# A change to a kernel

A Trainium2 kernel in raw Bass. Each change is traced through the code before it is run; then its result is given, and at the end why.

## The inputs

From the reference program:

~~~python
D_MODEL = 1024
BATCH = 1
SEQ = 512
DEPTH = 1
NORM_EPS = 1e-6
N_MOD = 6
RW_HEADS = 8
RW_HEAD_DIM = 64
RW_WIDTH = RW_HEADS * RW_HEAD_DIM
RW_DECAY_LORA = 64
RW_AAA_LORA = 64
RW_GATE_LORA = 128
RW_GN_EPS = 64e-5
RW_COLS = 3 * RW_WIDTH + RW_DECAY_LORA + RW_AAA_LORA + RW_GATE_LORA
NSA_HEADS = 8
NSA_KV_GROUPS = 2
NSA_HPG = NSA_HEADS // NSA_KV_GROUPS
NSA_HEAD_DIM = 64
NSA_WIDTH = NSA_HEADS * NSA_HEAD_DIM
NSA_KV_WIDTH = NSA_KV_GROUPS * NSA_HEAD_DIM
NSA_N_BRANCH = 3
NSA_COLS = NSA_WIDTH + 6 * NSA_KV_WIDTH + NSA_N_BRANCH * NSA_HEADS
CMP_LEN = 32
CMP_STRIDE = 16
CMP_RATIO = CMP_LEN // CMP_STRIDE
CMP_HIDDEN = 256
SEL_BLK = 64
SEL_RATIO = SEL_BLK // CMP_STRIDE
SEL_TOPN = 16
WINDOW = 512
Q_BLK = 128
ROPE_THETA = 10000.0
MASK_NEG = -1e30
SEL_FORCE = 1e9
N_BRANCHES = 2
MERGE_COLS = N_BRANCHES * D_MODEL
IN_COLS = RW_COLS + NSA_COLS + MERGE_COLS
N_EXPERT_GROUPS = 4
EXPERTS_PER_GROUP = 8
N_EXPERTS = N_EXPERT_GROUPS * EXPERTS_PER_GROUP
~~~

The reference program's inputs, by name, type and shape:

~~~text
x: float32 [1, 512, 1024]
c: float32 [1, 1024]
w_ada: float32 [1, 1024, 6144]
b_ada: float32 [1, 6144]
norm_mix_g: float32 [1, 1024]
w_in: float32 [1, 1024, 5144]
rwkv_mu: float32 [1, 1792]
rwkv_w0: float32 [1, 512]
rwkv_w2: float32 [1, 64, 512]
rwkv_a0: float32 [1, 512]
rwkv_a2: float32 [1, 64, 512]
rwkv_g2: float32 [1, 128, 512]
rwkv_kk: float32 [1, 512]
rwkv_ka: float32 [1, 512]
rwkv_rk: float32 [1, 8, 64]
rwkv_ln_w: float32 [1, 512]
rwkv_ln_b: float32 [1, 512]
cmp_pe_k: float32 [1, 32, 64]
cmp_w1_k: float32 [1, 2048, 256]
cmp_w2_k: float32 [1, 256, 64]
cmp_pe_v: float32 [1, 32, 64]
cmp_w1_v: float32 [1, 2048, 256]
cmp_w2_v: float32 [1, 256, 64]
p_rwkv: float32 [1, 512, 1024]
p_nsa: float32 [1, 512, 1024]
w_out: float32 [1, 1024, 1024]
norm_ffn_g: float32 [1, 1024]
w_router_grp: float32 [1, 1024, 4]
b_router_grp: float32 [1, 4]
w_router_exp: float32 [1, 1024, 32]
b_router_exp: float32 [1, 32]
moe_w_gate: float32 [1, 32, 1024, 512]
moe_w_up: float32 [1, 32, 1024, 512]
moe_w_down: float32 [1, 32, 512, 1024]
norm_final_g: float32 [1024]
~~~

## The kernel

This version passes the check below. Parts that the changes do not touch are left out, as marked.

~~~python
from contextlib import ExitStack
import numpy as np
import concourse.bass as bass
from concourse import mybir
P = 128
D = 1024
T = 512
NT = T // P
KD = D // P
RW = 512
HEADS = 8
HD = 64
CT = RW // P
RW_COLS = 3 * RW + 64 + 64 + 128
ZT_TILES = RW_COLS // P
# ... lines 16 to 19 left out
E = 32
EG = 8
NG = 4
EH = 512
HALF = P // 2
NPAIR = E // 2
OVER = 2 * T // HALF - 1
NBLK = NPAIR + OVER
R = 9
# ... lines 29 to 35 left out
I32 = mybir.dt.int32
# ... lines 37 to 40 left out
def constants():
# ... lines 42 to 59 left out
    half = HD // 2
# ... lines 61 to 68 left out
    seen = np.concatenate([end, [T]])[None, :] <= np.arange(T)[:, None]
# ... lines 70 to 78 left out
    parts["tile_down"] = np.broadcast_to(NT - np.tile(np.arange(NT), 2), (P, 2 * NT))
    parts["entry_down"] = np.broadcast_to(2 * NT - np.arange(2 * NT), (P, 2 * NT))
    late = lambda k: 2 if k == "headspread" else 1 if k.startswith("lvl") else 0
    at, cols, n, common = {}, [], 0, 0
# ... lines 83 to 125 left out
def build(nc, A, out):
# ... lines 127 to 131 left out
    total, arrived, fills, turn_of = [0] * R, [], [0] * R, []
# ... lines 133 to 139 left out
    with ExitStack() as top:
        stage_sems = []
        def sem(name):
            stage_sems.append(nc.alloc_semaphore(name))
            return stage_sems[-1]
# ... lines 145 to 148 left out
        def alloc(ctx, name, shape, dt=F32):
            return ctx.enter_context(nc.sbuf_tensor(name, shape, dt))
# ... lines 151 to 159 left out
        ps = top.enter_context(nc.psum_tensor("ps", [P, 8, 512], F32))
# ... lines 161 to 163 left out
        y_dram = nc.dram_tensor("y_dram", [2 * T, D], F32).ap()
        def C(name):
            a, b = at[name]
            return cst[:, a:b]
        unit_in = [nc.alloc_semaphore(f"unit_in{s}") for s in range(R)]
        unit_free = [nc.alloc_semaphore(f"unit_free{s}") for s in range(R)]
        s_const = sem("s_const")
        s_part = [sem(f"s_part{n}") for n in range(2 * FRONT)]
# ... lines 172 to 175 left out
        def need(eng, name):
            n = index[name]
            eng.wait_ge(unit_in[where[n]], arrived[n])
        def give_back(eng, name):
            eng.sem_inc(unit_free[where[index[name]]], 1)
        def load_units(eng, first, last):
            for n in range(first, last):
                if turn_of[n]:
                    eng.wait_ge(unit_free[where[n]], turn_of[n])
# ... lines 185 to 194 left out
        class Chain:
            def __init__(self, eng, s):
                self.eng, self.s, self.n = eng, s, 0
            def __call__(self, ins):
                self.n += 1
                ins.then_inc(self.s, 1)
                self.eng.wait_ge(self.s, self.n)
        mixers = top.enter_context(ExitStack())
        zrT = alloc(mixers, "zrT", [P, ZT_TILES, T])
# ... lines 204 to 241 left out
        vrep = alloc(stage1, "vrep", [P, 512])
# ... lines 243 to 261 left out
        rT, kT_, vT = zrT[:, 0:4, :], zrT[:, 4:8, :], zrT[:, 8:12, :]
        DK = -float(np.exp(-0.5))
        def chunks(ap):
            return ap.rearrange("p (c t) -> p c t", c=NT)
        s_c, s_h, s_small = sem("s_c"), sem("s_h"), sem("s_small")
        s_csig, s_dve, s_bf, s_par, s_parT = sem("s_csig"), sem("s_dve"), sem("s_bf"), sem("s_par"), sem("s_parT")
        s_acc, s_modp, s_mod, s_zp, s_ze, s_zbz, s_shift = (sem(f"s_{x}") for x in
# ... lines 269 to 274 stand in the diff
            sem(f"w_{n}") for n in "ld th kk sq ss lp e rk use b A rn pool job jobA jobD".split())
        junk1 = ps[:, 6:8, :].rearrange("p b n -> p (b n)")
        s_ak, s_pk, s_csil = sem("s_ak"), sem("s_pk"), sem("s_csil")
        acc1 = early[:, 0:2 * D]
        x_sq, x_ms, x_rt, x_rs, x_sc, x_T, x_ev, s_u1 = (sem(f"x_{n}") for n in "sq ms rt rs sc T ev u1".split())
        xss, xms, xrt, xrs = (n1s[:, n, :] for n in range(4))
        ztiles = [("T", f"zr{t // 4}", t, P * (t % 4)) for t in range(ZT_TILES)]
        ztiles += [("q", "q", i, 0) for i in range(NT)]
        ztiles += [("T", "kcvc", ZT_TILES + t, P * t) for t in range(2)]
# ... lines 284 to 309 left out
        with nc.Block() as block:
# ... lines 311 to 328 left out
            def _(pool):
# ... lines 330 to 335 left out
                row = 0
                for name in ("rwkv_mu", "rwkv_w0", "rwkv_a0", "rwkv_kk", "rwkv_ka"):
                    v = A[name].rearrange("a (t p) -> (a t) p", p=P)
                    pool.dma_start(parr[row:row + v.shape[0], :], v).then_inc(s_par, 16)
# ... lines 340 to 356 left out
                pool.memset(vrep[:, :], 0.0).then_inc(c_v0, 1)
                pool.memset(kcT[:, :], 0.0).then_inc(c_v0, 1)
                pool.memset(zb[:, :, 0:1], 0.0).then_inc(s_zbz, 1)
# ... lines 360 to 365 stand in the diff
                    pool.wait_ge(w_rk, c + 1)
                    link(pool.tensor_tensor(av[:, :], kkn[:, c, :], av[:, :], ALU.mult))
                    pool.wait_ge(w_e, 3 * (c + 1))
                    pool.wait_ge(w_A, c + 1)
                    pool.tensor_tensor(bt[:, c, :], av[:, :], eis[c % 2][:, :], ALU.mult).then_inc(w_b, 1)
                for i in range(NT):
                    pool.wait_ge(s_ze, 21 + i)
                    for b in range(2):
                        k = kv[:, i, 256 * b:256 * b + 128].rearrange("p (h d) -> p h d", d=32)
                        kh = kv[:, i, 256 * b:256 * b + 128].rearrange("p (g c d) -> p g c d", c=2, d=32)
                        t, s_ = (rope_k[:, x_, :].rearrange("p (h d) -> p h d", d=32) for x_ in range(2))
# ... lines 377 to 386 left out
                for n in range(2):
# ... lines 388 to 394 left out
                    pool.sem_inc(c_blk, 1)
                pool.wait_ge(c_ld, 96)
            @block.scalar
            def _(act):
# ... lines 399 to 419 left out
                for n, (kind, _, i, _) in enumerate(ztiles):
# ... lines 421 to 457 left out
                    if n == 13:
                        act.wait_ge(s_shift, 13)
                        act.activation(zrT[0:HD, 12, :], zrT[0:HD, 12, :], ACT.Tanh).then_inc(w_th, 1)
                    if n == 14:
                        act.wait_ge(s_shift, 14)
                        act.activation(zrT[:, 13, :], zrT[:, 13, :], ACT.Sigmoid).then_inc(w_th, 1)
# ... lines 464 to 494 left out
                for n in range(2):
                    act.wait_ge(c_g1, n + 1)
                    act.activation(h2, h1, ACT.Tanh, scale=float(np.sqrt(2 / np.pi))).then_inc(c_th, 1)
            @block.vector
            def _(dve):
# ... lines 500 to 502 left out
                dve.sem_inc(s_csil, 1)
                def ada(u):
# ... lines 505 to 513 left out
                    dve.sem_inc(s_acc, 1)
                for k in range(KD):
# ... lines 516 to 524 left out
                    if k == 1:
# ... lines 526 to 528 left out
                        dve.reciprocal(xrs, xrt).then_inc(x_rs, 1)
                dve.wait_ge(s_ak, KD)
                dve.sem_inc(s_acc, 4)
# ... lines 532 to 539 left out
                dve.sem_inc(s_mod, 4)
# ... lines 541 to 546 left out
                def scan_and_key(c):
# ... lines 548 to 557 left out
                    dve.sem_inc(w_lp, 1)
# ... lines 559 to 577 left out
                def compressed_hidden(k, c):
# ... lines 579 to 585 left out
                    dve.sem_inc(w_jobD, 1)
                    dve.wait_ge(c_th, 2 + c)
                    if c == 0:
                        dve.scalar_tensor_tensor(hidk[:, :, :, :].rearrange("p t g n -> p (t g n)"), h2, 1.0, hx, ALU.add,
                                                 ALU.mult).then_inc(c_h, 1)
# ... lines 591 to 596 stand in the diff
                            dve.tensor_copy(hidv[:, t, :, :, 0:NCMP], h3v[:, t, :, :].unsqueeze(2)
                                            .to_broadcast([P, 2, 4, NCMP])).then_inc(c_h, 1)
                def compressed_out(k, c):
                    if c:
# ... lines 601 to 607 left out
                for n in range(len(ztiles) + 1):
# ... lines 609 to 620 left out
                    if n == 10:
                        dve.wait_ge(w_jobA, by_act[job_at["H", 0]])
                        link(dve.tensor_scalar(norms[:, :], norms[:, :], 1e-12, None, ALU.max))
                        dve.reciprocal(norms[:, :], norms[:, :]).then_inc(w_rn, 1)
                    for k, what, c in jobs_after(n - 1, "SBPKC"):
                        dve.wait_ge(w_job, k + 1)
                        if what == "P":
# ... lines 628 to 630 left out
                            dve.sem_inc(c_pe, 1)
# ... lines 632 to 646 left out
                    if zg0 + 4 <= n < zg0 + 4 + NT:
# ... lines 648 to 651 left out
                        t, s_ = (v.rearrange("p (h d) -> p h d", d=32) for v in (zd[:, 0:512], wtab[:, :]))
# ... lines 653 to 660 left out
            def _(pe):
# ... lines 662 to 684 left out
                def column_sums(s_):
                    pe.wait_ge(s_ak, KD - s_)
# ... lines 687 to 759 left out
                pe.transpose(ps[:, 6, 0:34], parr[:, :], C("ident")[0:34, 0:34]).then_inc(s_parT, 1)
# ... lines 761 to 775 left out
                for n, (kind, name, i, c0) in enumerate(ztiles):
# ... lines 777 to 803 left out
                    if 6 <= n < 6 + CT:
# ... lines 805 to 811 left out
                        if c == CT - 1:
                            pe.wait_ge(w_ss, CT)
                            pe.sem_inc(w_job, 1)
# ... lines 815 to 841 left out
        GI = NI // CT
# ... lines 843 to 845 left out
        with nc.Block() as block:
# ... lines 847 to 865 left out
            def _(dve):
                link = Chain(dve, a_dve)
                dve.tensor_copy(causal_bf[:, :], C("causal")).then_inc(a_bf, 1)
                dve.tensor_copy(ident_bf[:, :], C("ident")).then_inc(a_bf, 1)
# ... lines 870 to 877 left out
                def rows(g):
# ... lines 879 to 953 left out
            def _(pe):
                ident = C("ident")
# ... lines 956 to 996 left out
                def weighted(t):
                    j, i, b = items[t]
                    evicted(t)
                    first, last = t % GI == 0, t % GI == GI - 1
# ... lines 1001 to 1098 left out
        ld, lm, xm, xt, t1 = ([alloc(chunk, f"{n}{q_}", [P, 2, 4, HD]) for q_ in range(2)]
# ... lines 1100 to 1124 left out
        with nc.Block() as block:
# ... lines 1126 to 1163 left out
            def _(dve):
# ... lines 1165 to 1196 left out
                def state_out(c):
                    dve.wait_ge(g_s, c + 1)
                    for p_ in range(2):
                        r0 = HD * p_
                        new = ps[r0:r0 + HD, 6, :].rearrange("p (c n) -> p c n", c=CT)[:, :, r0:r0 + HD]
                        st = state[r0:r0 + HD, :, :]
# ... lines 1203 to 1248 left out
            def _(act):
                def lower(c):
# ... lines 1251 to 1254 left out
                    act.activation(ld[c % 2][r, :, :, :], gb[c % 2][r, :, :, 1, 0:HD], ACT.Copy).then_inc(g_ldA, 1)
# ... lines 1256 to 1300 left out
            def _(pe):
                ident = C("ident")
# ... lines 1303 to 1439 left out
        q_g, q_fin, q_dve, q_pool = (sem(f"q_{n}") for n in "g fin dve pool".split())
        with nc.Block() as block:
# ... lines 1442 to 1465 left out
            def _(pe):
                pe.wait_ge(q_ld, 48)
                for i in range(NT):
                    pe.matmul(ps[:, i, :], zrT[:, 13, P * i:P * i + P], g2[:, :], start=True, stop=True).then_inc(q_g, 1)
        stage3.close()
# ... lines 1471 to 1480 stand in the diff
        fss, frt = (alloc(top, f"f{n}", [P, NT]) for n in ("ss", "rt"))
        uT = alloc(top, "uT2", [P, KD, T])
        more.append(alloc(top, "ring2", [P, R2 - RP, SLOT]))
        mg = alloc(top, "mg", [P, NT, D])
        more += [mod[:, 1:5, :].rearrange("p a n -> p (a n)"), mg[:, :, :].rearrange("p i n -> p (i n)"),
                 uT[:, :, :].rearrange("p k t -> p (k t)")]
        hdT_ = alloc(top, "hdT", [P, EH])
        tmps = zrT[:, 12:14, :]
        wr = alloc(top, "wr", [P, KD, NG + E])
# ... lines 1490 to 1496 left out
        (m_yT, m_yTe, m_p, m_mg, m_mT, m_mTe, m_o, m_h, m_dve, m_h0, m_g, m_wr, m_lg, m_bias, m_wg) = (
            sem(f"m_{n}") for n in "yT yTe p mg mT mTe o h dve h0 g wr lg bias wg".split())
        m_gt = [sem(f"m_gt{n}") for n in range(2)]
        n2s = alloc(top, "n2s", [P, 4, NT])
        xss2, xms2, xrt2, xrs2 = (n2s[:, n, :] for n in range(4))
        n2_sq, n2_ms, n2_rt, n2_rs, n2_u, n2_row, n2_T, n2_ev = (sem(f"n2_{n}") for n in "sq ms rt rs u row T ev".split())
        scratch = uT[:, :, :].rearrange("p k t -> p (k t)")
        used = [0]
        def rb(name, shape, dt=F32):
            n = int(np.prod(shape[1:]))
            words = (n + 1) // 2 if dt == BF16 else n
            v = scratch[0:shape[0], used[0]:used[0] + words]
            used[0] += words
            v = v if dt == F32 else v.bitcast(dt)[:, 0:n]
            axes = "abcd"[:len(shape) - 1]
            return v.rearrange(f"p ({' '.join(axes)}) -> p {' '.join(axes)}", **dict(zip(axes, shape[1:])))
        lg = rb("lg", [P, NT, NG + E])
        gmax, gsum, gpick, m12, e2, den = (rb(n, [P, NT] if n != "m12" else [P, 2, NT]) for n in
# ... lines 1515 to 1520 left out
        oh = rb("oh", [P, 2, NT, E])
        ohb = rb("ohb", [P, NT, E], BF16)
        rank = rb("rank", [P, NT, E])
        cnt, nov, ovi, ovs = (rb(n, [P, E]) for n in ("cnt", "nov", "ovi", "ovs"))
        rx, ex, sx, kx, mx_, bx, px, ox, qx = (rb(n, [P, 2, NT]) for n in "r e s k m b p o q".split())
        at_place = rb("at_place", [P, 2 * NT, P], BF16)
        oh_blk = rb("oh_blk", [P, 2 * NT, NBLK])
        at_block = rb("at_block", [P, 2 * NT, 2, NBLK], BF16)
# ... lines 1529 to 1534 stand in the diff
        kst = rb("kst", [P, 2 * NT, NS])
        ov8 = rb("ov8", [1, 16])
        assert used[0] <= KD * T
        r_a, r_b, r_e, r_oh, r_rk, r_dve, r_at, r_tab, r_sl, r_ov, r_row = (
            sem(f"r_{n}") for n in "a b e oh rk dve at tab sl ov row".split())
        xg = zrT[:, 0:4, :].rearrange("p (b a) n -> p b (a n)", b=2)
        xgT = zrT[:, 4:8, :].rearrange("p (b a) (k t) -> p b (a k) t", b=2, t=P)
        yo = zrT[:, 8:12, :].rearrange("p (b a) n -> p b (a n)", b=2)
        act_g, hd = zrT[:, 12, :], zrT[:, 13, :]
        hdT = hdT_[:, :].rearrange("p (j t) -> p j t", t=P)
        x_in = [sem(f"x_in{q_}") for q_ in range(2)]
# ... lines 1546 to 1557 stand in the diff
                pos = 2 * "gu".index(kind)
            elif kind == "d":
                pos = 4 + 6 * b + (4 if b < NPAIR - 1 else 0)
            else:
                pos = 4 + 6 * (b - 1) + 2 * "gu".index(kind)
            pos += half
            return order[pos % R], pos // R
        def expert_slot(s_, k):
            return ring_slot(s_).rearrange("p (k n) -> p k n", k=k)
        def load_expert(eng, kind, b):
            for half in range(2):
                s_, turns = place_of(kind, b, half)
                if turns == 0 and s_ == 6:
                    eng.wait_ge(n2_u, NT)
# ... lines 1572 to 1578 stand in the diff
                e_ = 2 * b + half
                src = dn[e_] if kind == "d" else gu["gu".index(kind)][e_]
                eng.dma_start(expert_slot(s_, 4 if kind == "d" else KD), src).then_inc(unit_in[s_], 16)
        def need_expert(eng, kind, b):
            out = []
            for half in range(2):
                s_, turns = place_of(kind, b, half)
                eng.wait_ge(unit_in[s_], 16 * turns + (total[s_] + 16))
                out.append(expert_slot(s_, 4 if kind == "d" else KD))
            return out
        def expert_done(eng, kind, b):
            for half in range(2):
                eng.sem_inc(unit_free[place_of(kind, b, half)[0]], 1)
# ... lines 1592 to 1597 stand in the diff
            with eng.If(n_over > 0):
                first()
                with eng.Fori(0, OVER) as v:
                    body(v)
                if last is not None:
                    last()
        ya = [(uT, mg)[j][:, :, :].rearrange("p a b -> p (a b)")[:, D * i:D * i + D] for i in range(NT) for j in range(2)]
        f_in = [sem(f"f_in{n}") for n in range(2 * NT)]
        f_ld, f_eps, f_h, f_sq, f_rt, f_o, f_out, f_dve = (sem(f"f_{n}") for n in "ld eps h sq rt o out dve".split())
        out_t = out[0].rearrange("(i p) d -> i p d", p=P)
        with nc.Block() as block:
            @block.sync
            def _(sp):
# ... lines 1611 to 1617 left out
                sp.dma_start(wr[:, :, 0:NG], A["w_router_grp"][0].rearrange("(p k) n -> p k n", k=KD)).then_inc(m_wr, 16)
                sp.dma_start(wr[:, :, NG:], A["w_router_exp"][0].rearrange("(p k) n -> p k n", k=KD)).then_inc(m_wr, 16)
# ... lines 1620 to 1624 left out
                    sp.wait_ge(m_mg, 2 * (i - 1))
                    gate(i)
                for kind, b in (("g", 0), ("u", 0), ("g", 1), ("u", 1), ("d", 0)):
                    load_expert(sp, kind, b)
# ... lines 1629 to 1635 stand in the diff
                    e_ = sp.value_load(over[0:1, bass.ds(v, 1)], min_val=0, max_val=E - 1)
                    for m in range(2):
                        sp.dma_start(expert_slot(m, KD), gu[m][e_]).then_inc(v_ld, 16)
# ... lines 1639 to 1652 stand in the diff
                for i in range(NT):
                    sp.wait_ge(f_o, i + 1)
                    sp.dma_start(out_t[i], ya[2 * i]).then_inc(f_out, 16)
                sp.wait_ge(f_out, 16 * NT)
            @block.gpsimd
            def _(pool):
# ... lines 1659 to 1662 left out
                pool.memset(xg, 0.0).then_inc(x_clear, 1)
# ... lines 1664 to 1668 left out
                def gather(b):
                    q_ = b % 2
                    wait(pool, e_xT, b - 1)
                    pool.indirect_dma_start(xg[:, q_, :], None, u2_dram,
                                            bass.IndirectOffsetOnAxis(ap=slots[:, b:b + 1], axis=0),
                                            bounds_check=T - 1, oob_is_err=False)\
                        .then_inc(x_in[q_], 16)
                def store(b):
                    pool.wait_ge(e_y, 2 * b + 2)
                    pool.indirect_dma_start(y_dram, bass.IndirectOffsetOnAxis(ap=y_at[:, b:b + 1], axis=0), yo[:, b % 2, :],
                                            None, bounds_check=2 * T - 1, oob_is_err=False)\
                        .then_inc(y_st[b % 2], 16)
                pool.wait_ge(r_sl, 1)
                pool.wait_ge(x_clear, 1)
                gather(0)
                gather(1)
                pool.wait_ge(r_ya, 1)
# ... lines 1686 to 1711 stand in the diff
            def _(act):
                for n in range(NT):
                    act.wait_ge(m_yT, n + 1)
                    act.activation(yrT[:, :, P * n:P * n + P], ps[:, n, :].rearrange("p (j t) -> p j t", j=4), ACT.Copy)\
# ... lines 1716 to 1738 left out
                act.activation(e2[:, :], e2[:, :], ACT.Exp).then_inc(r_e, 1)
# ... lines 1740 to 1744 left out
                def finish(b):
                    act.wait_ge(e_hT, b + 1)
                    wait(act, e_d, 2 * b)
                    act.activation(hdT, ps[:, 6, :].rearrange("p (j t) -> p j t", j=4), ACT.Copy).then_inc(e_he, 1)
# ... lines 1749 to 1753 left out
                def first():
                    act.wait_ge(e_hd, NPAIR)
                def body(v):
                    act.wait_ge(v_g, v + 1)
                    act.activation(act_g, ps[:, 0, :], ACT.Silu).then_inc(v_sl, 1)
# ... lines 1759 to 1761 left out
                for i in range(NT):
                    act.wait_ge(f_h, i + 1)
# ... lines 1764 to 1770 left out
            def _(dve):
                link = Chain(dve, m_dve)
                for n in range(8):
                    i, j = n // 2, n % 2
                    cols = slice(512 * j, 512 * j + 512)
# ... lines 1776 to 1781 left out
                    dve.tensor_tensor(mg[:, i, cols], tmps[:, 0, :], tmps[:, 1, :], ALU.add).then_inc(m_mg, 1)
                dve.wait_ge(m_mg, 8)
                dve.sem_inc(unit_free[R2 - 1], 1)
# ... lines 1785 to 1788 left out
                for i in range(NT):
                    for j in range(2):
                        cols = slice(512 * j, 512 * j + 512)
                        dve.wait_ge(m_o, n + 1)
                        link(dve.tensor_tensor(tmps[:, 0, :], ps[:, 4 + n % 3, :], mod[:, 2, cols], ALU.mult))
                        dve.tensor_tensor(h[:, i, cols], h[:, i, cols], tmps[:, 0, :], ALU.add).then_inc(m_h, 1)
# ... lines 1795 to 1799 left out
                    dve.reciprocal(xrs2[:, i:i + 1], xrt2[:, i:i + 1]).then_inc(n2_rs, 1)
# ... lines 1801 to 1815 left out
                TT, TS = dve.tensor_tensor, dve.tensor_scalar
# ... lines 1817 to 1828 left out
                TT(ge[:, :, :], lgg, wide(gmax[:, :], NG), ALU.subtract).then_inc(r_a, 1)
# ... lines 1830 to 1844 left out
                TT(ohb[:, :, :], oh[:, 0, :, :], oh[:, 1, :, :], ALU.add).then_inc(r_oh, 1)
                R_, E_, S_, K_, M_, B_, X_, O_, Q_ = (v[:, :, :] for v in (rx, ex, sx, kx, mx_, bx, px, ox, qx))
                TT(e2[:, :], m12[:, 1, :], m12[:, 0, :], ALU.subtract).then_inc(r_b, 1)
# ... lines 1848 to 1876 left out
                TT(at_place[:, :, :], C("iota").unsqueeze(1).to_broadcast([P, 2 * NT, P]),
                   xq.unsqueeze(2).to_broadcast([P, 2 * NT, P]), ALU.is_equal).then_inc(r_at, 1)
                link(TT(oh_blk[:, :, :], C("iota")[:, 0:NBLK].unsqueeze(1).to_broadcast([P, 2 * NT, NBLK]),
                        bq.unsqueeze(2).to_broadcast([P, 2 * NT, NBLK]), ALU.is_equal))
                TS(at_block[:, :, 0, :], oh_blk[:, :, :], C("place"), None, ALU.mult).then_inc(r_at, 1)
                TT(at_block[:, :, 1, :], oh_blk[:, :, :], C("tile_down").unsqueeze(2).to_broadcast([P, 2 * NT, NBLK]),
                   ALU.mult).then_inc(r_at, 1)
                TT(at_entry[:, :, :], oh_blk[:, :, :], C("entry_down").unsqueeze(2).to_broadcast([P, 2 * NT, NBLK]),
                   ALU.mult).then_inc(r_row, 1)
# ... lines 1886 to 1891 stand in the diff
                dve.wait_ge(r_e, 2)
# ... lines 1893 to 1906 stand in the diff
                        .then_inc(e_xe, 1)
                def gated(b):
                    dve.wait_ge(e_u, b + 1)
                    expert_done(dve, "u", b)
# ... lines 1911 to 1918 stand in the diff
                        else:
# ... lines 1920 to 1926 stand in the diff
                    gated(b)
# ... lines 1928 to 1937 stand in the diff
                    dve.wait_ge(v_sl, v + 1)
# ... lines 1939 to 1965 stand in the diff
            def _(pe):
                ident = C("ident")
                for n in range(NT):
                    src = yr(n)
                    for j in range(4):
                        ins = pe.transpose(ps[:, n, P * j:P * j + P], src[:, j, :], ident)
# ... lines 1972 to 2000 left out
                pe.sem_inc(unit_free[0], 1)
# ... lines 2002 to 2069 left out
                ins.then_inc(r_ent, 1)
# ... lines 2071 to 2090 left out
                def hidden(b):
                    pe.wait_ge(e_hd, b + 1)
                    wait(pe, e_he, b)
                    src = hd.rearrange("t (p j) -> t j p", j=4)
                    for j in range(4):
                        ins = pe.transpose(ps[:, 6, P * j:P * j + P], src[:, j, :], ident)
                    ins.then_inc(e_hT, 1)
                def down(b):
                    w = need_expert(pe, "d", b)
# ... lines 2100 to 2111 stand in the diff
                for b in range(1, NPAIR):
                    product("g", b)
                    hidden(b - 1)
                    product("u", b)
                    if b + 1 < NPAIR:
                        tokens(b + 1)
                    down(b - 1)
                hidden(NPAIR - 1)
                down(NPAIR - 1)
                def first():
                    pe.wait_ge(e_y, 2 * NPAIR)
                    pe.wait_ge(e_xe, NPAIR)
                def body(v):
                    pe.wait_ge(v_x, 16 * v + 16)
# ... lines 2126 to 2128 left out
                    ins.then_inc(v_xT, 1)
                    pe.wait_ge(v_xe, v + 1)
                    pe.wait_ge(v_ld, 48 * v + 48)
# ... lines 2132 to 2135 left out
                    ins.then_inc(v_g, 1)
                    pe.wait_ge(v_hd, v + 1)
                    src = hd.rearrange("t (p j) -> t j p", j=4)
                    for j in range(4):
                        ins = pe.transpose(ps[:, 6, P * j:P * j + P], src[:, j, :], ident)
                    ins.then_inc(v_hT, 1)
                    pe.wait_ge(v_he, v + 1)
                    for c in range(2):
                        for j in range(4):
# ... lines 2145 to 2151 stand in the diff
        'b_router_grp', 'w_router_exp', 'b_router_exp', 'moe_w_gate', 'moe_w_up', 'moe_w_down', 'norm_final_g']
def kernel(**inputs):
    import numpy as _np
    import concourse.bacc as _bacc
# ... lines 2156 to 2170 left out
~~~

## The check

Each version is built for the chip and then run in the instruction-level simulator with its race detector on. The run must end, and the outputs must be finite and agree with the reference within bounds. A version can fail by a data race, a semaphore race, a deadlock, NaN or inf, wrong values, a read of memory that it has not written, or a refusal by the build. The simulator fills memory that was never written with NaN and refuses most reads of bytes that still belong to an earlier tile.

## Change 1, to the kernel above

~~~diff
--- before.py
+++ after.py
@@ -269,6 +269,7 @@
             "acc modp mod zp ze zbz shift".split())
         c_ld, c_pe, c_kc, c_blk, c_g1, c_th, c_h, c_kT, c_dve, c_v0 = (
             sem(f"c_{n}") for n in "ld pe kc blk g1 th h kT dve v0".split())
+        c_fill = sem("c_fill")
         s_gd = [sem(f"s_gd{n}") for n in range(2)]
         (w_ld, w_th, w_kk, w_sq, w_ss, w_lp, w_e, w_rk, w_use, w_b, w_A, w_rn, w_pool, w_job,
          w_jobA, w_jobD) = (
@@ -360,6 +361,9 @@
                 pool.wait_ge(s_small, 48)
                 pool.wait_ge(s_par, 96)
                 pool.wait_ge(w_ld, 64)
+                pool.wait_ge(c_v0, 2)
+                pool.dma_start(y_dram.rearrange("(p b) (a d) -> p (b a) d", p=P, a=2),
+                               vrep[:, :].unsqueeze(1).to_broadcast([P, 4 * T // P, 512])).then_inc(c_fill, 16)
                 for c in range(CT):
                     pool.wait_ge(w_jobD, by_dve[job_at["S", c]])
                     pool.wait_ge(w_jobA, by_act[job_at["A", c]])
@@ -591,6 +595,7 @@
                         dve.wait_ge(c_h, 1)
                     else:
                         dve.wait_ge(c_v0, 2)
+                        dve.wait_ge(c_fill, 16)
                         link(dve.scalar_tensor_tensor(h3, h2, 1.0, hx, ALU.add, ALU.mult))
                         h3v = h3.rearrange("p (t g n) -> p t g n", t=2, g=2)
                         for t in range(2):
@@ -1471,10 +1476,13 @@
         rwkv.close()
         end_stage()
         h = alloc(top, "h", [P, NT, D])
-        wts = alloc(top, "wts", [P, NT, 2])
+        wts = alloc(top, "wts", [P, 2, NT])
+        tok_at, w_at = (alloc(top, n, [P, NBLK]) for n in ("tok_at", "w_at"))
+        ovw = alloc(top, "ovw", [P, 2])
+        toks = alloc(top, "toks", [P, NT])
         slots = alloc(top, "slots", [P, NBLK], I32)
         over = alloc(top, "over", [1, 16], I32)
-        idx = alloc(top, "idx", [P, 2], I32)
+        idx = alloc(top, "idx", [P, 1], I32)
         y_at = alloc(top, "y_at", [P, NBLK], I32)
         gf = mod[:, 0, :]
         eps = alloc(top, "eps", [P, 1])
@@ -1529,6 +1537,8 @@
         at_entry = rb("at_entry", [P, 2 * NT, NBLK], BF16)
         hi = rb("hi", [P, NBLK])
         hi2 = rb("hi2", [P, NBLK])
+        w_blk = rb("w_blk", [P, 2 * NT, NBLK])
+        w_part = rb("w_part", [P, 3, 2 * NT, NBLK], BF16)
         in0 = rb("in0", [1, OVER, E])
         NS = T // HALF - 1
         nst = rb("nst", [P, E, NS])
@@ -1546,12 +1556,14 @@
         y_st = [sem(f"y_st{q_}") for q_ in range(2)]
         e_xT, e_xe, e_g, e_sl, e_u, e_hd, e_hT, e_he, e_d, e_y = (
             sem(f"e_{n}") for n in "xT xe g sl u hd hT he d y".split())
-        v_ld, v_idx, v_row, v_x, v_xT, v_xe, v_g, v_sl, v_hd, v_hT, v_he, v_d, v_y, v_st, v_seen = (
-            sem(f"v_{n}") for n in "ld idx row x xT xe g sl hd hT he d y st seen".split())
+        v_ld, v_idx, v_x, v_xT, v_xe, v_g, v_sl, v_hd, v_hT, v_he, v_d, v_y, v_seen = (
+            sem(f"v_{n}") for n in "ld idx x xT xe g sl hd hT he d y seen".split())
         gu = [A[f"moe_w_{n}"][0].rearrange("e (p k) n -> e p k n", k=KD) for n in ("gate", "up")]
         dn = A["moe_w_down"][0].rearrange("e (p j) n -> e p j n", j=4)
         order = (1, 2, 0, 5, 3, 4, 6, 7, 8)
-        x_clear, r_ya, r_ent = sem("x_clear"), sem("r_ya"), sem("r_ent")
+        x_clear, r_ya, r_ent, r_wp, r_wt = (sem(n) for n in ("x_clear", "r_ya", "r_ent", "r_wp", "r_wt"))
+        e_mat, e_diag, e_wat, e_dve, f_c = (sem(n) for n in ("e_mat", "e_diag", "e_wat", "e_dve", "f_c"))
+        v_tok, v_wt, v_m1, v_m2, v_m, v_cm, v_c = (sem(f"v_{n}") for n in "tok wt m1 m2 m cm c".split())
         y_rows = y_dram.rearrange("(j i p) d -> i j p d", j=2, p=P)
         def place_of(kind, b, half):
             if b == 0 and kind != "d":
@@ -1572,7 +1584,7 @@
                 elif turns == 0 and s_ == 7:
                     eng.wait_ge(n2_row, 16 * NT)
                 elif turns == 0 and s_ == 8:
-                    eng.wait_ge(r_ent, 1)
+                    eng.wait_ge(r_wt, 1)
                     eng.wait_ge(r_ov, 1)
                 else:
                     eng.wait_ge(unit_free[s_], turns + fills[s_])
@@ -1592,6 +1604,14 @@
         def wait(eng, s_, v):
             if v > 0:
                 eng.wait_ge(s_, v)
+        def matrix(b):
+            return zrT[:, 2 + b % 2, :].rearrange("p (i t) -> p i t", i=NT)
+        diag = wr[:, :, :].rearrange("p k n -> p (k n)")[:, 0:2 * P].rearrange("p (j t) -> p j t", j=2)
+        yo_over = zrT[:, 6:8, :].rearrange("p a n -> p (a n)")
+        mat_over = zrT[:, 0, :].rearrange("p (i t) -> p i t", i=NT)
+        bank_of = (0, 4, 6, 2)
+        def two_banks(i):
+            return ps[:, bank_of[i]:bank_of[i] + 2, :].rearrange("p b n -> p (b n)")
         def further(eng, first, body, last=None):
             eng.wait_ge(r_ov, 1)
             n_over = eng.value_load(over[0:1, OVER:16], min_val=0, max_val=OVER)
@@ -1629,7 +1649,20 @@
                 for b in range(2, NPAIR):
                     for kind in "gud":
                         load_expert(sp, kind, b - (kind == "d"))
-                load_expert(sp, "d", NPAIR - 1)
+                for c in range(2):
+                    for half in range(2):
+                        s_, turns = place_of("d", NPAIR - 1, half)
+                        if c == 0:
+                            sp.wait_ge(unit_free[s_], turns + fills[s_])
+                        sp.dma_start(expert_slot(s_, 4)[:, :, 512 * c:512 * c + 512],
+                                     dn[2 * NPAIR - 2 + half][:, :, 512 * c:512 * c + 512]).then_inc(unit_in[s_], 16)
+                for q_ in range(2):
+                    sp.wait_ge(y_st[q_], 16 * (NPAIR // 2 - 1))
+                    s_, turns = place_of("g", NPAIR - 1, q_)
+                    sp.wait_ge(unit_free[s_], turns + 1 + fills[s_])
+                for i in range(NT):
+                    for j in range(2):
+                        sp.dma_start(ya[2 * i + j], y_rows[i, j]).then_inc(f_in[2 * i + j], 16)
                 def first():
                     sp.wait_ge(e_d, 2 * NPAIR)
                 def body(v):
@@ -1639,14 +1672,7 @@
                     sp.dma_start(expert_slot(2, 4), dn[e_]).then_inc(v_ld, 16)
                     sp.wait_ge(v_d, v + 1)
                     sp.sem_inc(v_seen, 1)
-                def last():
-                    sp.wait_ge(v_st, 16 * OVER)
-                for q_ in range(2):
-                    sp.wait_ge(y_st[q_], 16 * (NPAIR // 2))
-                further(sp, first, body, last)
-                for i in range(NT):
-                    for j in range(2):
-                        sp.dma_start(ya[2 * i + j], y_rows[i, j]).then_inc(f_in[2 * i + j], 16)
+                further(sp, first, body)
                 sp.wait_ge(m_wr, 80)
                 sp.wait_ge(m_h0, 16)
                 sp.wait_ge(f_ld, 16)
@@ -1686,26 +1712,23 @@
                 for b in range(NPAIR):
                     if b + 2 < NPAIR:
                         gather(b + 2)
-                    store(b)
+                    if b < NPAIR - 2:
+                        store(b)
                 for q_ in range(2):
-                    pool.wait_ge(y_st[q_], 16 * (NPAIR // 2))
+                    pool.wait_ge(y_st[q_], 16 * (NPAIR // 2 - 1))
                 def first():
                     pool.wait_ge(e_xT, NPAIR)
+                    pool.wait_ge(e_wat, 1)
                 def body(v):
                     pool.tensor_copy(idx[:, 0:1], slots[:, bass.ds(v + NPAIR, 1)]).then_inc(v_idx, 1)
-                    pool.tensor_copy(idx[:, 1:2], y_at[:, bass.ds(v + NPAIR, 1)]).then_inc(v_row, 1)
+                    pool.tensor_copy(ovw[:, 0:1], tok_at[:, bass.ds(v + NPAIR, 1)]).then_inc(v_tok, 1)
+                    pool.tensor_copy(ovw[:, 1:2], w_at[:, bass.ds(v + NPAIR, 1)]).then_inc(v_wt, 1)
                     pool.wait_ge(v_idx, v + 1)
-                    pool.sem_inc(v_seen, 1)
-                    pool.wait_ge(v_row, v + 1)
                     pool.sem_inc(v_seen, 1)
                     pool.indirect_dma_start(xg[:, 0, :], None, u2_dram,
                                             bass.IndirectOffsetOnAxis(ap=idx[:, 0:1], axis=0),
                                             bounds_check=T - 1, oob_is_err=False).then_inc(v_x, 16)
-                    pool.wait_ge(v_y, 2 * v + 2)
-                    pool.sem_inc(v_seen, 1)
-                    pool.indirect_dma_start(y_dram, bass.IndirectOffsetOnAxis(ap=idx[:, 1:2], axis=0), yo[:, 0, :],
-                                            None, bounds_check=2 * T - 1, oob_is_err=False).then_inc(v_st, 16)
-                    pool.wait_ge(v_st, 16 * v + 16)
+                    pool.wait_ge(v_c, NT * v + NT)
                     pool.sem_inc(v_seen, 1)
                 further(pool, first, body)
             @block.scalar
@@ -1886,6 +1909,7 @@
                 dve.wait_ge(r_tab, 1)
                 link(TS(hi[:, :], ps[:, 2, NBLK:2 * NBLK], -float(P), float(T), ALU.mult, ALU.add))
                 dve.tensor_tensor(slots[:, :], hi[:, :], ps[:, 2, 0:NBLK], ALU.add).then_inc(r_sl, 1)
+                link(dve.scalar_tensor_tensor(tok_at[:, :], hi[:, :], -float(T), ps[:, 2, 0:NBLK], ALU.add, ALU.add))
                 dve.wait_ge(r_ent, 1)
                 link(TS(hi2[:, :], ps[:, 3, 0:NBLK], -float(P), 2.0 * T, ALU.mult, ALU.add))
                 dve.tensor_tensor(y_at[:, :], hi2[:, :], ps[:, 2, 0:NBLK], ALU.add).then_inc(r_ya, 1)
@@ -1893,14 +1917,20 @@
                 link(dve.tensor_reduce(gsum[:, :], ge[:, :, :], AX, ALU.add))
                 link(TS(den[:, :], e2[:, :], 1.0, None, ALU.add))
                 link(TT(den[:, :], den[:, :], gsum[:, :], ALU.mult))
-                link(dve.reciprocal(wts[:, :, 0], den[:, :]))
-                link(TT(wts[:, :, 1], wts[:, :, 0], e2[:, :], ALU.mult))
+                link(dve.reciprocal(wts[:, 0, :], den[:, :]))
+                link(TT(wts[:, 1, :], wts[:, 0, :], e2[:, :], ALU.mult))
                 link(TT(in0[:, :, :], ovi[0:1, :].unsqueeze(1).to_broadcast([1, OVER, E]),
                         C("iota")[0:1, 0:OVER].unsqueeze(2).to_broadcast([1, OVER, E]), ALU.is_le))
                 link(dve.tensor_reduce(ov8[:, 0:OVER], in0[:, :, :], AX, ALU.add))
                 link(TS(ov8[:, 0:OVER], ov8[:, 0:OVER], E - 1.0, None, ALU.min))
                 link(dve.tensor_copy(ov8[:, OVER:16], ovi[0:1, E - 1:E]))
                 dve.tensor_copy(over[:, :], ov8[:, :]).then_inc(r_ov, 1)
+                link(TT(w_blk[:, :, :], oh_blk[:, :, :], wts[:, :, :].rearrange("p j i -> p (j i)").unsqueeze(2)
+                        .to_broadcast([P, 2 * NT, NBLK]), ALU.mult))
+                for m in range(2):
+                    link(dve.tensor_copy(w_part[:, m, :, :], w_blk[:, :, :]))
+                    link(TT(w_blk[:, :, :], w_blk[:, :, :], w_part[:, m, :, :], ALU.subtract))
+                dve.tensor_copy(w_part[:, 2, :, :], w_blk[:, :, :]).then_inc(r_wp, 1)
                 def tokens(b):
                     dve.wait_ge(e_xT, b + 1)
                     dve.tensor_copy(xgT[:, b % 2, :, :], ps[:, 4:6, :].rearrange("p b (k t) -> p (b k) t", k=4))\
@@ -1911,8 +1941,8 @@
                     dve.wait_ge(e_sl, b + 1)
                     wait(dve, e_hT, b)
                     dve.tensor_tensor(hd, act_g, ps[:, 1, :], ALU.mult).then_inc(e_hd, 1)
-                def finish(b):
-                    for c in range(2):
+                def finish(b, *one):
+                    for c in one or range(2):
                         dve.wait_ge(e_d, 2 * b + c + 1)
                         if c == 0:
                             wait(dve, y_st[b % 2], 16 * (b // 2))
@@ -1920,7 +1950,17 @@
                             expert_done(dve, "d", b)
                         dve.tensor_tensor(yo[:, b % 2, 512 * c:512 * c + 512], ps[:, 2 + c, :],
                                           mod[:, 5, 512 * c:512 * c + 512], ALU.mult).then_inc(e_y, 1)
+                e_link = Chain(dve, e_dve)
+                def places(b):
+                    e_link(dve.scalar_tensor_tensor(toks[:, :], C("tile_down")[:, 0:NT], float(P),
+                                                    tok_at[:, b:b + 1].to_broadcast([P, NT]), ALU.mult, ALU.add))
+                    e_link(TT(matrix(b), C("iota").unsqueeze(1).to_broadcast([P, NT, P]),
+                              toks[:, :].unsqueeze(2).to_broadcast([P, NT, P]), ALU.is_equal))
+                    e_link(TS(matrix(b), matrix(b), w_at[:, b:b + 1], None, ALU.mult))
+                    dve.sem_inc(e_mat, 1)
                 tokens(0)
+                dve.wait_ge(r_wt, 1)
+                dve.tensor_copy(w_at[:, :], ps[:, 3, 2 * NBLK:3 * NBLK]).then_inc(e_wat, 1)
                 gated(0)
                 tokens(1)
                 for b in range(1, NPAIR):
@@ -1928,10 +1968,26 @@
                     if b + 1 < NPAIR:
                         tokens(b + 1)
                     finish(b - 1)
-                finish(NPAIR - 1)
+                    if b == NPAIR - 2:
+                        dve.wait_ge(e_wat, 1)
+                        places(NPAIR - 2)
+                        places(NPAIR - 1)
+                        for j in range(2):
+                            dve.tensor_scalar(diag[:, j, :], C("ident"), wts[:, j, NT - 1:NT], None, ALU.mult)\
+                                .then_inc(e_diag, 1)
+                f_link = Chain(dve, f_dve)
+                def summed(i):
+                    for j in range(2):
+                        dve.wait_ge(f_in[2 * i + j], 16)
+                        f_link(dve.scalar_tensor_tensor(h[:, i, :], ya[2 * i + j], wts[:, j, i:i + 1], h[:, i, :], ALU.mult,
+                                                        ALU.add))
+                finish(NPAIR - 1, 0)
+                summed(0)
+                finish(NPAIR - 1, 1)
+                for i in range(1, NT - 1):
+                    summed(i)
                 def first():
-                    for q_ in range(2):
-                        dve.wait_ge(y_st[q_], 16 * (NPAIR // 2))
+                    pass
                 def body(v):
                     dve.wait_ge(v_xT, v + 1)
                     dve.tensor_copy(xgT[:, 0, :, :], ps[:, 4:6, :].rearrange("p b (k t) -> p (b k) t", k=4)).then_inc(v_xe, 1)
@@ -1939,27 +1995,38 @@
                     dve.tensor_tensor(hd, act_g, ps[:, 1, :], ALU.mult).then_inc(v_hd, 1)
                     dve.wait_ge(v_hT, v + 1)
                     dve.tensor_copy(hdT, ps[:, 6, :].rearrange("p (j t) -> p j t", j=4)).then_inc(v_he, 1)
+                    dve.wait_ge(v_tok, v + 1)
+                    dve.scalar_tensor_tensor(toks[:, :], C("tile_down")[:, 0:NT], float(P),
+                                             ovw[:, 0:1].to_broadcast([P, NT]), ALU.mult, ALU.add).then_inc(v_m1, 1)
+                    dve.wait_ge(v_m1, v + 1)
+                    TT(mat_over, C("iota").unsqueeze(1).to_broadcast([P, NT, P]),
+                       toks[:, :].unsqueeze(2).to_broadcast([P, NT, P]), ALU.is_equal).then_inc(v_m2, 1)
+                    dve.wait_ge(v_m2, v + 1)
+                    dve.sem_inc(v_seen, 1)
+                    dve.wait_ge(v_wt, v + 1)
+                    TS(mat_over, mat_over, ovw[:, 1:2], None, ALU.mult).then_inc(v_m, 1)
                     dve.wait_ge(v_d, v + 1)
                     for c in range(2):
-                        dve.tensor_tensor(yo[:, 0, 512 * c:512 * c + 512], ps[:, 2 + c, :],
+                        dve.tensor_tensor(yo_over[:, 512 * c:512 * c + 512], ps[:, 2 + c, :],
                                           mod[:, 5, 512 * c:512 * c + 512], ALU.mult).then_inc(v_y, 1)
-                further(dve, first, body)
-                link = Chain(dve, f_dve)
+                    for i in range(NT):
+                        dve.wait_ge(v_cm, NT * v + i + 1)
+                        dve.tensor_tensor(h[:, i, :], h[:, i, :], two_banks(i), ALU.add).then_inc(v_c, 1)
+                def last():
+                    dve.wait_ge(v_c, NT * OVER)
+                further(dve, first, body, last)
                 dve.wait_ge(f_ld, 16)
-                def summed(i):
-                    dve.wait_ge(f_in[2 * i], 16)
-                    link(dve.scalar_tensor_tensor(h[:, i, :], ya[2 * i], wts[:, i, 0:1], h[:, i, :], ALU.mult, ALU.add))
-                    dve.wait_ge(f_in[2 * i + 1], 16)
-                    dve.scalar_tensor_tensor(h[:, i, :], ya[2 * i + 1], wts[:, i, 1:2], h[:, i, :], ALU.mult, ALU.add)\
-                        .then_inc(f_h, 1)
+                def whole(i):
+                    dve.wait_ge(f_c, i + 1)
+                    dve.tensor_tensor(h[:, i, :], h[:, i, :], two_banks(i), ALU.add).then_inc(f_h, 1)
                 def normed(i):
                     dve.wait_ge(f_rt, i + 1)
-                    link(dve.reciprocal(frt[:, i:i + 1], frt[:, i:i + 1]))
+                    f_link(dve.reciprocal(frt[:, i:i + 1], frt[:, i:i + 1]))
                     dve.scalar_tensor_tensor(ya[2 * i], h[:, i, :], frt[:, i:i + 1], gf, ALU.mult, ALU.mult)\
                         .then_inc(f_o, 1)
-                summed(0)
+                whole(0)
                 for i in range(1, NT):
-                    summed(i)
+                    whole(i)
                     normed(i - 1)
                 normed(NT - 1)
             @block.tensor
@@ -2100,12 +2167,22 @@
                     pe.wait_ge(e_he, b + 1)
                     wait(pe, e_y, 2 * b)
                     for c in range(2):
+                        if b == NPAIR - 1 and c:
+                            for half in range(2):
+                                s_, turns = place_of("d", b, half)
+                                pe.wait_ge(unit_in[s_], 16 * turns + (total[s_] + 32))
                         for j in range(4):
                             for r in range(2):
                                 ins = pe.matmul(ps[HALF * r:HALF * r + HALF, 2 + c, :], hdT[:, j, HALF * r:HALF * r + HALF],
                                                 w[r][:, j, 512 * c:512 * c + 512], start=(j == 0), stop=(j == 3))
                         ins.then_inc(e_d, 1)
                 tokens(0)
+                pe.wait_ge(r_wp, 1)
+                for m in range(3):
+                    for n in range(2 * NT):
+                        ins = pe.matmul(ps[:, 3, 2 * NBLK:3 * NBLK], at_place[:, n, :], w_part[:, m, n, :],
+                                        start=(m + n == 0), stop=(m == 2 and n == 2 * NT - 1))
+                ins.then_inc(r_wt, 1)
                 product("g", 0)
                 product("u", 0)
                 tokens(1)
@@ -2145,7 +2222,30 @@
                             ins = pe.matmul(ps[:, 2 + c, :], hdT[:, j, :], expert_slot(2, 4)[:, j, 512 * c:512 * c + 512],
                                             start=(j == 0), stop=(j == 3))
                     ins.then_inc(v_d, 1)
-                further(pe, first, body)
+                    pe.wait_ge(v_y, 2 * v + 2)
+                    pe.wait_ge(v_m, v + 1)
+                    for i in range(NT):
+                        for c in range(2):
+                            ins = pe.matmul(ps[:, bank_of[i] + c, :], mat_over[:, i, :], yo_over[:, 512 * c:512 * c + 512],
+                                            start=True, stop=True)
+                        ins.then_inc(v_cm, 1)
+                def last():
+                    pe.wait_ge(v_c, NT * OVER)
+                further(pe, first, body, last)
+                pe.wait_ge(e_y, 2 * NPAIR)
+                pe.wait_ge(e_mat, 2)
+                for i in range(NT):
+                    if i == NT - 1:
+                        pe.wait_ge(e_diag, 2)
+                        for j in range(2):
+                            pe.wait_ge(f_in[2 * i + j], 16)
+                    for c in range(2):
+                        cols = slice(512 * c, 512 * c + 512)
+                        terms = [(diag[:, j, :], ya[2 * i + j][:, cols]) for j in range(2)] if i == NT - 1 else []
+                        terms += [(matrix(b)[:, i, :], yo[:, b % 2, cols]) for b in (NPAIR - 2, NPAIR - 1)]
+                        for m, (one, rows) in enumerate(terms):
+                            ins = pe.matmul(ps[:, bank_of[i] + c, :], one, rows, start=(m == 0), stop=(m == len(terms) - 1))
+                    ins.then_inc(f_c, 1)
 _INS = ['x', 'c', 'w_ada', 'b_ada', 'norm_mix_g', 'w_in', 'rwkv_mu', 'rwkv_w0', 'rwkv_w2', 'rwkv_a0', 'rwkv_a2',
         'rwkv_g2', 'rwkv_kk', 'rwkv_ka', 'rwkv_rk', 'rwkv_ln_w', 'rwkv_ln_b', 'cmp_pe_k', 'cmp_w1_k', 'cmp_w2_k',
         'cmp_pe_v', 'cmp_w1_v', 'cmp_w2_v', 'p_rwkv', 'p_nsa', 'w_out', 'norm_ffn_g', 'w_router_grp',
~~~

### Trace

1. Hunks in order.
   - 269: new semaphore `c_fill`.
   - 360: pool DMA fills `y_dram` from `vrep`.
   - 591: dve waits on `c_fill` before writing `h3`.
   - 1471: `wts` becomes [P,2,NT]; new `tok_at`, `w_at`, `ovw`, `toks`; `idx` has one column.
   - 1529: scratch `w_blk`, `w_part`.
   - 1546: semaphores added, `v_row` and `v_st` dropped.
   - 1572: the first load into slot 8 waits on `r_wt`.
   - 1592: views `matrix`, `diag`, `yo_over`, `mat_over`, `two_banks`.
   - 1629: the last "d" load is split by columns; the `ya` loads move ahead of the overflow loop.
   - 1686: no stores for the last two blocks; new overflow body for pool.
   - 1886 to 1939: dve computes token positions, weight parts, one-hot matrices, and a new tail.
   - 2100, 2145: pe waits for the halves of "d", does the weight matmul into bank 3 columns 62:93, and combines into banks (0,1), (4,5), (6,7), (2,3).

2. Fill. `y_dram` is [1024, 1024]. With p=128 and a=2, b=8, so the view is [128,16,512], and `4 * T // P` = 16. The source is [128,16,512] with a zero step, which a source may have. `vrep` and `kcT` are each memset with +1 on `c_v0`, and pool waits for 2. dve waits `c_fill` 16 before the `h3` write. Rows that are never stored therefore read as zero, and the later stores sit blocks behind this wait. Closed.

3. Position arithmetic. `tok_at` = hi - T + place = place - 128*(NT - t). For tile i, `toks` = 128*(NT - i) + tok_at = place + 128*(t - i), inside 0..127 only for i = t. An empty slot gives tok_at = 0 and toks of at least 128, so no match. `wts` flattened as "p j i" has 2*NT columns, in the j-major order of `oh[P,2,NT,E]`. Three bf16 parts preserve the weight closely. The values hold.

4. Bank 3. PE's weight matmul waits `r_wp`, which dve raises after its `hi2` read of bank 3. dve copies columns 62:93 to `w_at` before `gated(0)`. PE's `down(0)` reaches bank 3 only after `e_he` 1, which follows `e_hd` 1 and therefore that copy. `start` is set only at m+n == 0. No conflict and no cycle, since `r_wp` precedes dve's `tokens(0)`.

5. Scratch. Added words: w_blk 8*31 = 248, w_part 744 bf16 = 372, together 620. The printed `rb` sizes come to about 2790 before that, and some allocations are left out, so the total against 4096 cannot be formed. Slot 8's first load waits `r_wt` and `r_ov`; `r_wt` follows every read of `w_part` and `at_place`.

6. Reused zrT tiles. `matrix(14)` and `matrix(15)` are zrT 2 and 3, inside `xg[:,1]`. They are written after dve's `tokens(15)`, whose `e_xT` 16 says that block 15's transposes have read `xg[:,1]`. `mat_over` is zrT 0, written after `v_xT`; the next gather waits `v_c` 4v+4. `yo_over` is zrT 6:8, the odd `xgT`, written after `v_d`. `yo` is not touched by the overflow body. `diag` needs 256 words of wr's 288, after the router has finished. All close.

7. The `ya` loads. g of block 15 has pos 88 and 89: order[7] = 7 and order[8] = 8, turn 9. The next positions, 90 to 95, use slots 1, 2, 0, 5, 3, 4, so 7 and 8 are not refilled. sp waits `unit_free` at turns + 1 + fills for both. `y_st` 16*7 matches the stores 0,2..12 and 1,3..13. Each load has its own `f_in`. dve reads after `f_in`, and PE reads tile 3 after both of its `f_in`. Closed.

8. Split "d" load. Block 15's halves are pos 94 and 95: slots 3 and 4, turn 10. sp issues, per slot, columns 0:512 with `.then_inc(unit_in[s_], 16)`, then columns 512:1024 with the same increment on the same semaphore. Only `if c == 0:` carries a wait, on `unit_free`. Let B = 160 + total[s_]. After both finish, the value is B+32.

9. Question: can PE's first wait be met by the wrong increments? `need_expert` waits `16 * turns + (total[s_] + 16)` = B+16. The c = 1 wait, at B+32, comes only after the c = 0 column loop has begun. Nothing makes sp hold the second DMA until the first has landed, or until PE has passed B+16. The Trainium skill's DMA page states that up to 16 engines post their increments independently, and that with two DMAs in flight on one semaphore the wait for the first can pass early on the second's increments. For example, 12 from the first and 4 from the second give B+16 while some of columns 0:512 are missing. PE then reads `w[r][:, j, 0:512]`.

10. Question: does the shared sp queue order them? The same page says that completion is not FIFO per issuing engine, and that issuing on one queue is no substitute for a semaphore wait. Elsewhere in the printed code such intermediate waits are avoided: `f_in` has one semaphore per load, `v_ld` waits the full 48 for three loads, and `finish` waits for the previous store of the same `y_st`. On earlier turns `unit_free` orders a slot's next load behind PE's use. This wait has no such ordering, so the fault follows from the printed lines.

11. PE tail banks. Waiting `e_y` 32 covers dve's reads of banks 2 and 3, and bank 0 and 1 reads precede `e_hd`; `e_xe` and `e_he` were waited on before. In the overflow body PE waits `v_y` and `v_m` before combining, and `v_xe`, `v_hd`, `v_he` cover banks 4/5, 0/1 and 6. The next trip waits for the gather, which waits `v_c`. Closed.

12. Progress. `finish(15, 0)` needs `e_d` 31; `summed(0)` needs `f_in`, which needs g15 freed and store(13), both earlier. `finish(15, 1)` needs `e_d` 32, for which PE waits only on the second halves. sp issues those before its `ya` waits. No cycle. `one or range(2)` yields (0,) or (1,) as intended, and "d" is released only at c = 1.

13. Overflow handshakes. pool rewrites `idx` and `ovw` only after `v_c` 4v+4, raised by dve's last additions, which come after its `ovw` reads. `v_tok` and `v_wt` each have one increment per trip, and `v_m1`, `v_m2` are self-waits of dve. Tile 3 of h is left out of `summed` and completed through `diag` and `whole(3)`, so nothing is added twice.

14. Weighing. Arithmetic, banks, aliases and progress hold where printed. The one fault is the B+16 wait on `unit_in[3]` and `unit_in[4]`, which increments of two unordered DMAs can meet. It stands on the route every run takes, whatever the routing. The forecast is that the detector reports a semaphore race there; the remaining doubt is whether it treats DMAs of one queue as finishing in order.

Verdict before the run: it fails with a semaphore race (chance of passing: 23 in 100).

### Result

The version failed with a semaphore race.

~~~text
SemaphoreRace: PE (I-8362) waits for semaphore $103 unit_in3 >= 192, which can be met by SP (I-5673) (incremented it to 192) and also by SP (I-5676) (incremented it to 208): on hardware the wait may pass after either.
~~~

## Trying a fix

Step 9 found this fault: with B = 176, PE's wait for 192 on `unit_in3` counts I-5673, while SP's I-5676 raises it to 208. `unit_in[4]` has the same slip. Each second column half needs its own semaphore, which keeps both loads in flight.

~~~diff
--- before.py
+++ after.py
@@ -1564,4 +1564,5 @@
         x_clear, r_ya, r_ent, r_wp, r_wt = (sem(n) for n in ("x_clear", "r_ya", "r_ent", "r_wp", "r_wt"))
         e_mat, e_diag, e_wat, e_dve, f_c = (sem(n) for n in ("e_mat", "e_diag", "e_wat", "e_dve", "f_c"))
+        d_in = [sem(f"d_in{n}") for n in range(2)]
         v_tok, v_wt, v_m1, v_m2, v_m, v_cm, v_c = (sem(f"v_{n}") for n in "tok wt m1 m2 m cm c".split())
         y_rows = y_dram.rearrange("(j i p) d -> i j p d", j=2, p=P)
@@ -1656,5 +1657,6 @@
                             sp.wait_ge(unit_free[s_], turns + fills[s_])
                         sp.dma_start(expert_slot(s_, 4)[:, :, 512 * c:512 * c + 512],
-                                     dn[2 * NPAIR - 2 + half][:, :, 512 * c:512 * c + 512]).then_inc(unit_in[s_], 16)
+                                     dn[2 * NPAIR - 2 + half][:, :, 512 * c:512 * c + 512])\
+                            .then_inc(d_in[half] if c else unit_in[s_], 16)
                 for q_ in range(2):
                     sp.wait_ge(y_st[q_], 16 * (NPAIR // 2 - 1))
@@ -2170,6 +2172,5 @@
                         if b == NPAIR - 1 and c:
                             for half in range(2):
-                                s_, turns = place_of("d", b, half)
-                                pe.wait_ge(unit_in[s_], 16 * turns + (total[s_] + 32))
+                                pe.wait_ge(d_in[half], 16)
                         for j in range(4):
                             for r in range(2):
~~~

Each wait of PE now counts all the increments of one DMA: `unit_in` for columns 0:512, `d_in[half]` at 16 for the rest. Slots 3 and 4 have no later printed `unit_in` wait that would miss the moved 16. The new risks are two more semaphores, whose total is not printed, and a second fault in the tail or overflow loop that the first one hid. The printed orderings there hold, so a pass is likely. Chance of passing: 81 in 100.

The patched version passed the check.

The run confirms the cure in the simulator; the patched version was not run on a chip. Both column loads stay in flight, and no part of the change is given up. "needs its own semaphore" is too strong: an SP wait for the first part on `unit_in[s_]` before issuing the second would also order them, at the cost of that overlap. The unchanged hunks passed together; no run tested one alone.

## Why change 1 failed

The deciding rule is in the Trainium skill's DMA page: two DMAs in flight on one semaphore can fill each other's count, because engines finish independently. That page reports stale data seen on trn2 from this pattern, so a chip could multiply by weights not yet landed.

Before the change, one DMA filled the whole slot per turn and the next load waited on `unit_free`, so one load at a time counted on this semaphore.

The trace in hindsight. The forecast was right. Steps 8 to 10 decided it, and they hold. The recount confirms positions 94 and 95, slots 3 and 4, turn 10, and 620 added scratch words.

The message settles step 14's doubt for this wait: the increments of these two DMAs of one queue on one semaphore are not taken as ordered. The trace named no second fault. The patched version passes with the other hunks unchanged, so the scratch total left open in step 5 fits, and the banks, reused tiles and progress hold in the simulator on the path that the run took. Whether that run entered the overflow loop, which `n_over` decides, is not printed. Step 2 rests on left-out lines for `hidv` sharing bytes with `vrep`.

To carry over. When one DMA is split into parts that a consumer awaits separately, check whether the parts share a semaphore while both in flight; an intermediate count then does not identify the part that landed, even on one issuing queue.
